# A change to a kernel

A Trainium2 kernel in Tile. Each change is traced through the code before it is run; then its result is given, and at the end why.

## The inputs

From the reference program:

~~~python
D_MODEL = 1024
BATCH = 1
SEQ = 512
DEPTH = 1
D_MIX = D_MODEL
DIFF_WIDTH = D_MIX // 2
DIFF_HEADS = 4
DIFF_QK_DIM = 64
DIFF_V_DIM = DIFF_WIDTH // DIFF_HEADS
NSA_WIDTH = D_MIX - DIFF_WIDTH
NSA_HEADS = 8
NSA_HEAD_DIM = NSA_WIDTH // NSA_HEADS
NSA_KV_HEADS = 2
NSA_GROUP = NSA_HEADS // NSA_KV_HEADS
CMP_BLOCK = 32
CMP_STRIDE = 16
CMP_HIDDEN = 256
SEL_BLOCK = 64
SEL_TOPK = 8
N_LOCAL_BLOCKS = 2
FORCE_BONUS = 1000.0
WINDOW = 512
Q_BLOCK = 128
SEL_Q_BLOCK = 32
RMS_EPS = 1e-6
NEG_BIG = -1e30
COL_DIFF_Q = DIFF_HEADS * 2 * DIFF_QK_DIM
COL_DIFF_K = DIFF_HEADS * 2 * DIFF_QK_DIM
COL_DIFF_V = DIFF_WIDTH
COL_DIFF_Z = DIFF_WIDTH
COL_NSA_Q = NSA_WIDTH
COL_NSA_KV = 6 * NSA_KV_HEADS * NSA_HEAD_DIM
COL_NSA_Z = NSA_WIDTH
COL_NSA_GATE = 3 * NSA_HEADS
IN_COLS = COL_DIFF_Q + COL_DIFF_K + COL_DIFF_V + COL_DIFF_Z + COL_NSA_Q + COL_NSA_KV + COL_NSA_Z + COL_NSA_GATE
D_CONV = 512
CONV_K = 3
N_HEADS = 8
HEAD_DIM = 64
D_ATTN = N_HEADS * HEAD_DIM
N_IDX_HEADS = 8
def setup_inputs(seed=0):
    out = dict(first_inputs(seed))
    for name, value in second_inputs(seed + 1).items():
        if name != "x":
            out[name + "_2"] = value
    return out
def setup_inputs(seed=0):
    import zlib
    import numpy as np
    out = dict(_drawn_inputs(seed))
    spreads = {}
    factors = {'norm_g': 2.673,
     'diff_q_norm_g': 4.71,
     'diff_k_norm_g': 5.756,
     'diff_lambda_q1': 34.09,
     'diff_lambda_k2': 3.112,
     'diff_subln_g': 4.824,
     'nsa_q_norm_g': 8.0,
     'nsa_k_norm_g': 8.0,
     'cmp_pos': 3.667,
     'cmp_b1': 8.0,
     'g_mix_2': 2.696,
     'b_gate_2': 8.0,
     'g_ffn_2': 11.792,
     'g_final_2': 7.745,
     'rel_bias_2': 3.434}
    for name, (base, spread) in spreads.items():
        noise = np.random.default_rng([zlib.crc32(name.encode()), seed]).standard_normal(out[name].shape)
        drawn = base * np.exp(spread * noise) if base else spread * noise
        out[name] = __import__('jax').numpy.asarray(drawn.astype(out[name].dtype))
    for name, factor in factors.items():
        out[name] = (out[name] * factor).astype(out[name].dtype)
    return out
~~~

## The kernel

This version passes the check below. Parts that the changes do not touch are left out, as marked.

~~~python
import contextlib
import heapq
import math
import concourse.bass as bass
import concourse.tile as tile
from concourse import mybir
from concourse.masks import make_identity
F32 = mybir.dt.float32
F32R = mybir.dt.float32r
AF = mybir.ActivationFunctionType
OP = mybir.AluOpType
AX = mybir.AxisListType.X
P = 128
# ... lines 14 to 21 left out
LAG = {"hid": 6000, "qr": 7500, "kr": 4000, "q": 6000, "k": 11000, "nk": 9500, "i": 6500, "h": 8000, "pc": 7500, "od": 4000, "or": 3000}
FILL = {"b": 900, "c0": 1200, "c1": 2800, "d0": 2000, "d1": 2000, "d2": 500, "d3": 100, "i": 1100, "n0": 1000, "n1": 600, "n2": 1000, "n3": 5100, "t": 1900}
WAHEAD, LOADS, DNS = 3, 6, 4000.0
# ... lines 25 to 35 left out
BUFS = {"k8": 13, "k4": 16, "k2": 19, "kh": 4, "sm": 28}
def span(i):
    return (i + 1) * P
class Kernel:
# ... lines 40 to 51 left out
        self.after = None
# ... lines 53 to 63 left out
    def t(self, cls, shape, dt=F32, name="w"):
        return self.pool.tile(shape, dt, name=name, tag=cls, bufs=BUFS[cls])
# ... lines 66 to 80 left out
    def defer(self, ns, fn, tag=None):
        heapq.heappush(self.pending, (self.clock + ns, self.serial, tag, fn))
        self.serial += 1
    def flush(self, tag=None):
        was, self.busy = self.busy, True
        while True:
            due = [e for e in self.pending if tag is None or e[2] == tag]
            if not due:
                break
            e = min(due, key=lambda e: e[:2])
            self.pending.remove(e)
            heapq.heapify(self.pending)
            e[3]()
        self.busy = was
# ... lines 95 to 118 left out
        while self.tails if fn is None else fn in self.tails:
# ... lines 120 to 128 left out
    def ensure(self, *tags):
        for tag in tags:
            while tag not in self.done:
                assert self.step() or tag in self.done, tag
            self.drain(tag) if DRAIN else self.flush(tag)
# ... lines 134 to 153 left out
    def unit(self, srcs, nk, n, cls="k4", ns=5160.0):
        self.units.append((srcs, nk, n, cls, ns))
    def _load(self):
        srcs, nk, n, cls, _ = self.units[self.loaded]
        raw = self.t(cls, [P, nk, n], F32, "raw")
        for c0, ap in srcs:
            self.nc.sync.dma_start(raw[:, :, c0:c0 + ap.shape[-1]], ap)
        self.raws[self.loaded] = raw
        self.loaded += 1
    def _split(self):
        _, nk, n, cls, _ = self.units[self.split]
        raw = self.raws.pop(self.split)
        hi = self.t(cls, [P, nk, n], F32R, "whi")
        lo = self.t(cls, [P, nk, n], F32R, "wlo")
        self.nc.scalar.copy(hi, raw)
        every = POOL[self.phase]
        (self.nc.gpsimd if every and self.split % every == 0 else self.nc.vector).tensor_tensor(
            lo, raw, hi.bitcast(F32), op=OP.subtract)
# ... lines 172 to 189 left out
def krows(w, k0, nk, c0, n):
    return w[k0 * P:(k0 + nk) * P, c0:c0 + n].rearrange("(k p) n -> p k n", p=P)
# ... lines 192 to 203 left out
def build(tc, pool, psum, dram, h):
    nc = tc.nc
    K = Kernel(tc, pool, psum, dram, h)
    t, ps, defer, tick = K.t, K.ps, K.defer, K.tick
    V, A, G = nc.vector, nc.scalar, nc.gpsimd
# ... lines 209 to 212 left out
    wg, wu, wd = h["w_ffn_gate_2"][0], h["w_ffn_up_2"][0], h["w_ffn_down_2"][0]
# ... lines 214 to 220 left out
    def copy(eng, o, i):
        if eng is A:
            A.copy(o, i)
        else:
            eng.tensor_copy(o, i)
# ... lines 226 to 231 left out
    def gen_ii(tag, lhs, w, cols, n, parts, evac, packed=True, wr=None, beside=(), cls="k4", ns=5160.0):
        for k0, nk in parts:
            srcs, c = [], 0
            for c0, m in cols:
                srcs.append((c, krows(w, (wr or 0) + k0, nk, c0, m)))
                c += m
            K.unit(srcs, nk, n, cls, ns)
            for piece in beside:
                piece.load()
        per = 2 if packed else 1
        def gen():
            banks = None
            for pi, (k0, nk) in enumerate(parts):
# ... lines 245 to 248 left out
                for tt in range(NT):
                    a, bank = tt % per, banks[tt // per]
                    for k in range(nk):
                        K.mm3(bank[:, a, :], lhs(k0 + k, tt), (wh[:, k, :], wl[:, k, :]),
# ... lines 253 to 261 left out
    def gen_i(tag, rhs, w, tiles, evac, nk=8, base=0):
        per = 8 // nk
        groups = [tiles[a:a + per] for a in range(0, len(tiles), per)]
        for grp in groups:
            c0 = base + grp[0] * P
            K.unit([(0, krows(w, 0, nk, c0, P * len(grp)))], nk, P * len(grp))
# ... lines 268 to 282 left out
    def gen_tt(tag, lhs, w, nk, evac, per=1, cls="k4"):
        blocks = parts_of(nk, per)
        for k0, n in blocks:
            K.unit([(0, krows(w[0], w[1] + k0, n, 0, D))], n, D, cls)
        def gen():
            held = [K.take() for _ in blocks]
            for tt in range(NT):
                banks = [ps([P, T], name="acc") for _ in range(2)]
                for c in range(2):
                    s = slice(c * T, (c + 1) * T)
                    for (k0, n), (wh, wl) in zip(blocks, held):
                        for k in range(n):
                            K.mm3(banks[c], lhs(k0 + k, tt), (wh[:, k, s], wl[:, k, s]),
                                  k0 + k == 0, k0 + k == nk - 1)
# ... lines 297 to 329 left out
    def lhs_of(name):
        def f(k, tt):
            a = S[name]
            if K.pending:
                K.flush((name, tt))
# ... lines 335 to 337 left out
    def rhs_of(name):
        def f(k):
            a = S[name]
            for tt in range(NT if K.pending else 0):
                K.flush((name, tt))
            return a[0][k // 4][:, k % 4, :], a[1][k // 4][:, k % 4, :]
        return f
    xin = [t("k4", [P, D], F32, "xt") for _ in range(NT)]
    gB1 = t("k4", [P, D], F32, "gB")
# ... lines 347 to 379 left out
    def constants():
# ... lines 381 to 393 left out
        for c, nm in enumerate(("q1", "k1", "q2", "k2")):
            nc.sync.dma_start(lmb[:, c, :], bcast(h["diff_lambda_" + nm][0], 64))
# ... lines 396 to 404 left out
        V.tensor_scalar(maskc, dist, 0.0, NEG, op0=OP.is_gt, op1=OP.mult)
# ... lines 406 to 408 left out
        V.tensor_scalar(cmask, cmask, 0.0, NEG, op0=OP.is_gt, op1=OP.mult)
        V.tensor_scalar(rowok, rowok, 31.0, None, op0=OP.is_ge)
# ... lines 411 to 422 left out
    def relative_rows():
        nc.sync.dma_start(rbT, h["rel_bias_2"].rearrange("b h -> h b"))
        rel = t("k4", [P, 640], F32, "rel")[0:8]
# ... lines 426 to 446 left out
    def cls(n):
        return "k4" if n > 4 else "k2"
    def pair_split(src, n):
        q = t(cls(n), [P, n, 2, 64], F32R, "qs")
        A.copy(q[:, :, 0, :], src)
        V.tensor_sub(q[:, :, 1, :], src, f32(q[:, :, 0, :]))
# ... lines 453 to 460 left out
    def heads_T(src, n, t0, put, wait, tag):
        def go():
            for a in range(n):
                for eng, dst, srcs in put(a):
# ... lines 465 to 467 left out
                    copy(eng, dst[:, :, (t0 + a) * P:(t0 + a + 1) * P], f32(pt))
            tick()
        defer(wait, go, tag)
    def q_evac(dst, qrow, extra=None):
        def evac(t0, n, bank):
# ... lines 473 to 478 left out
            def go():
# ... lines 480 to 483 left out
                heads_T(qs, n, t0, lambda a: [(A, S[dst], [qs[:, 4 * a + c] for c in range(4)])], LAG["q"], dst)
            defer(LAG["qr"], go, dst)
        return evac
    def dk_evac(u):
        def evac(t0, n, bank):
            view = bank.rearrange("p a (c d) -> p (a c) d", d=64)
            r = head_rms(view, 8)
            R = t("k2", [P, 8, 64], F32, "R")
            G.tensor_tensor(R, GD[:, None, :].to_broadcast([P, 8, 64]), r[:, :, None].to_broadcast([P, 8, 64]),
                            op=OP.mult)
            def go():
# ... lines 495 to 497 left out
                heads_T(None, n, t0, lambda a: [(A, S["dKd%d" % u], [kh[:, 4 * a + c] for c in range(4)]),
                                                (V, S["dKl%d" % u], [kl[:, 4 * a + c] for c in range(4)])],
                        LAG["k"], "dk%d" % u)
            defer(LAG["kr"], go, "dk%d" % u)
# ... lines 502 to 511 left out
        V.tensor_scalar(ex, ex, 1.0, None, op0=OP.add)
        V.reciprocal(gates[:, tt, :], ex)
    def softmax_rows(sc, bias, scale, n, z):
        p = t("k2", [P, T], F32, "p")
        nm = sm(1)
        V.tensor_tensor_reduce(out=p[:, :n], in0=sc[:, :n], in1=bias, scale=-scale, scalar=3e38,
                               op0=OP.add, op1=OP.min, accum_out=nm)
        S["exp"] = A.activation(p[:, :n], p[:, :n], AF.Exp, scale=-1.0, bias=nm, accum_out=z).ins
        return p
    def new_PT():
        return ([t("k4", [P, 2, T], F32R, "PTa") for _ in range(2)],
                [t("k2", [P, 2, 256], F32R, "PTb") for _ in range(2)])
    def probs_T(p, i, PT):
# ... lines 525 to 531 left out
        for src, (dh, dl) in pieces:
            A.copy(dh, src)
            V.tensor_sub(dl, src, f32(dh))
# ... lines 535 to 569 left out
    held, spread_heads = [], [0]
    def diff_head(hd, fill):
# ... lines 572 to 574 left out
        def finish():
            if "dv%d" % u not in K.done:
                return defer(1000, finish, "diff")
# ... lines 578 to 584 left out
            def sums():
# ... lines 586 to 592 left out
                def spread():
                    if "dz" not in K.done:
                        return defer(1000, spread, "diff")
# ... lines 596 to 606 left out
                defer(LAG["or"], spread, "diff")
                tick()
            defer(LAG["od"], sums, "diff")
        for i in range(NT):
# ... lines 611 to 625 left out
            def go(i=i, p=pp[0], tail=tail):
# ... lines 627 to 631 left out
                if i == NT - 1:
                    defer(LAG2, finish, "diff")
            defer(LAG1 + 1000, go, "diff")
# ... lines 635 to 639 left out
    for u in range(2):
        for nm in ("dQ%d", "dKd%d", "dKl%d", "nQ%d", "nK%d"):
            MAKE[nm % u] = lambda: t("k8", [P, 4, T], F32R, "qk")
        MAKE["dV%d" % u] = lambda: t("k8", [P, 2, 4, 256], F32R, "dV")
    for nm in ("dz", "nz"):
        MAKE[nm] = lambda: t("k8", [P, 4, T], F32, "z")
# ... lines 646 to 649 left out
    def nv_make():
        return t("k4", [P, 2, 4, P], F32R, "nV")
    def nkv_evac(g):
        MAKE["nV%d" % g] = nv_make
        def evac(t0, n, bank):
            kv = bank.rearrange("p a (b v d) -> p (a b) v d", v=2, d=64)
            r = head_rms(kv[:, :, 0, :], 4)
            R = t("k2", [P, 2, 2, 64], F32, "R")
# ... lines 658 to 664 left out
            def go():
# ... lines 666 to 668 left out
                heads_T(None, n, t0, lambda a: [(A, S["nK%d" % g], [kh[:, 2 * a], kh[:, 2 * a + 1],
                                                                   kl[:, 2 * a], kl[:, 2 * a + 1]])],
                        LAG["nk"], "nkv%d" % g)
            defer(LAG["kr"], go, "nkv%d" % g)
        return evac
    KC = K.const([P, 64], "KC")
    def cmp_evac(m, o):
# ... lines 676 to 682 left out
        def go():
            Af = t("k4", [P, 16, 2, 32], F32, "Af")
# ... lines 685 to 696 left out
        defer(6000, go, "cmp")
    class Compress:
        def __init__(self, v):
            self.v, self.loaded, self.k0 = v, 0, 0
        def load(self):
            if self.loaded < 16:
                K.unit([(0, krows(cw1[self.v], self.loaded, 4, 0, 256))], 4, 256, ns=860.0)
                self.loaded += 4
        def step(self):
            k0, v = self.k0, self.v
            if k0 >= 16:
                return
            if k0 == 0:
                K.flush("cmp")
# ... lines 711 to 713 left out
            for k in range(4):
                a = At[:, k0 + k].rearrange("p l c -> p (l c)")
                K.mm(self.bank, a, wh[:, k, :], k0 + k == 0, False)
                K.mm(self.bank, a, wl[:, k, :], False, k0 + k == 15)
            self.k0 += 4
            if self.k0 == 16:
                H = t("k2", [P, 256], F32, "H")
                A.copy(H, self.bank)
                def go():
# ... lines 723 to 733 left out
                    if v:
                        defer(LAG["hid"], cmp_finish, "hid")
                defer(LAG["hid"], go, "hid")
            tick()
    def cmp_finish():
        for v in range(2):
# ... lines 740 to 744 left out
            if v == 0:
# ... lines 746 to 761 left out
                defer(2500, go, "kc")
            else:
# ... lines 764 to 770 left out
                def split():
                    VB = t("k4", [P, 8, P], F32R, "VB")
# ... lines 773 to 775 left out
                defer(5000, split, "vb")
            tick()
    def cmp_attention(g):
        st = {}
        def rows(tt):
# ... lines 781 to 785 left out
            nm, z = sm(4), sm(4)
            for c in range(4):
                V.tensor_tensor_reduce(out=s[:, c, :], in0=sc[:, c, :], in1=cmask[:, tt, :],
                                       scale=-2.0 ** -(4 * g + c + 1), scalar=3e38, op0=OP.add, op1=OP.min,
                                       accum_out=nm[:, c:c + 1])
            for c in range(4):
                A.activation(s[:, c, :], s[:, c, :], AF.Exp, scale=-1.0, bias=nm[:, c:c + 1],
# ... lines 793 to 812 left out
            defer(LAG["pc"], go, "pc%d" % g)
            tick()
        return rows
    def nsa_pair(j, fill, beside=None):
        g = j // 2
        st = {}
        def finish(item):
# ... lines 820 to 825 left out
            def close():
                second = "og" in st
                if "rows%d" % g not in K.done or second and "nz" not in K.done:
                    return defer(1000, close, "nsa")
                K.flush("pc%d" % g)
                K.flush("vb")
# ... lines 832 to 844 left out
        for item in range(4):
# ... lines 846 to 850 left out
            for i in range(NT):
# ... lines 852 to 861 left out
                def go(i=i, p=p, item=item, tail=tail):
# ... lines 863 to 867 left out
                    if i == NT - 1:
                        defer(LAG2, lambda item=item: finish(item), "nsa")
                defer(LAG1, go, "nsa")
# ... lines 871 to 878 left out
    def X_load(src):
        a = [t("k8", [P, NT, T], F32, "X") for _ in range(2)]
        for c in range(2):
            nc.sync.dma_start(a[c], src[:, c * T:(c + 1) * T].rearrange("(a p) n -> p a n", p=P))
# ... lines 883 to 908 left out
    def gain(name):
        g = t("k4", [P, D], F32, "gB")
        nc.sync.dma_start(g, bcast(h[name][0] if name != "g_final_2" else h[name], D))
        return g
    for nm in ("g_mix_2", "g_ffn_2", "g_final_2"):
        MAKE[nm] = lambda nm=nm: gain(nm)
    def next_norm(gname, tag, store=None):
        def evac(tt, banks):
# ... lines 917 to 920 left out
            defer(LAG["h"], lambda: put_hT(xn, tt, S[tag]), (tag, tt))
# ... lines 922 to 939 left out
    for nm in ORDER.split():
        nm, _, b = nm.partition(":")
        makers[nm](**({"beside": [cmp[int(v)] for v in b]} if b else {}))
    ends = {"d": ("diff", "oTd", 0), "n": ("nsa", "oTn", 4)}
    final = SEQ[-2]
    early = "d" if final == "n" else "n"
    K.after, nm, k0 = ends[early]
    for c0 in range(0, D, 256):
        gen_ii("%s%d" % (nm, c0), pair_lhs(nm), w_out, [(c0, 256)], 256, [(0, 4)], add_X(c0), wr=k0)
    K.after, nm, k0 = ends[final]
    gen_tt("wo", pair_lhs(nm), (w_out, k0), 4, next_norm("g_mix_2", "h2", X_store))
# ... lines 951 to 953 left out
    for u in range(2):
        for nm in ("iQ%d", "bQ%d"):
            MAKE[nm % u] = lambda: t("k8", [P, 4, T], F32R, "qk")
    for nm in ("iK", "bK"):
        MAKE[nm] = lambda: t("k4", [P, 2, T], F32R, "bK")
# ... lines 959 to 961 left out
    def i_evac(u):
        def evac(tt, n, bank):
            qs = pair_split(bank[:, 0, 0:256].rearrange("p (c d) -> p c d", d=64), 4)
            heads_T(None, 1, tt, lambda a: [(A, S["iQ%d" % u], [qs[:, c] for c in range(4)])], LAG["i"], "idx")
            if u == 0:
                kh, kl = dup_split(bank[:, :, 256:320], 1)
                heads_T(None, 1, tt, lambda a: [(V, S["iK"], [kh[:, 0], kl[:, 0]])], LAG["i"], "idx")
# ... lines 969 to 971 left out
    def bq_evac(u):
        def evac(tt, n, bank):
            src = bank[:, 0, 0:256].rearrange("p (c d) -> p c d", d=64)
            qs = t("k2", [P, 4, 2, 64], F32R, "qs")
            A.activation(qs[:, :, 0, :], src, AF.Copy, scale=0.125)
            V.scalar_tensor_tensor(qs[:, :, 1, :], src, 0.125, f32(qs[:, :, 0, :]), op0=OP.mult, op1=OP.subtract)
            heads_T(None, 1, tt, lambda a: [(A, S["bQ%d" % u], [qs[:, c] for c in range(4)])], LAG["i"], "bq")
            if u == 0:
                kh, kl = dup_split(bank[:, :, 256:320], 1)
                heads_T(None, 1, tt, lambda a: [(V, S["bK"], [kh[:, 0], kl[:, 0]])], LAG["i"], "bq")
            else:
                v = S["bV"]
                A.copy(v[:, tt, 0:64], bank[:, 0, 256:320])
                V.tensor_sub(v[:, tt, 64:P], bank[:, 0, 256:320], f32(v[:, tt, 0:64]))
        return evac
    MAKE["yc"] = lambda: [t("k8", [P, 4, T], F32R, "yc") for _ in range(2)]
    for c in range(4):
        MAKE["sg%d" % c] = lambda: t("k8", [P, 4, T], F32, "sg")
    def conv_evac(m, o):
        kind, c = m // 4, m % 4
        if kind == 1:
            S["cc"] = t("k2", [P, T], F32, "cc")
            A.copy(S["cc"], o)
        elif kind == 2:
            u = t("k2", [P, T], F32, "cu")
            V.tensor_tensor(u, o, S["cc"], op=OP.mult)
            y = t("k2", [P, T], F32, "cy")
            w = [vec[:, 16 + 4 * k + c:17 + 4 * k + c] for k in range(3)]
            A.activation(y, u, AF.Copy, scale=w[2])
            V.scalar_tensor_tensor(y[:, 1:], u[:, :T - 1], w[1], y[:, 1:], op0=OP.mult, op1=OP.add)
            V.scalar_tensor_tensor(y[:, 2:], u[:, :T - 2], w[0], y[:, 2:], op0=OP.mult, op1=OP.add)
            S["cy"] = y
        else:
            y = S["cy"]
            V.tensor_tensor(y, o, y, op=OP.mult)
            yh, yl = [a[:, c, :] for a in S["yc"]]
            A.copy(yh, y)
            V.tensor_sub(yl, y, f32(yh))
    def gate_evac(m, o):
        sg = S["sg%d" % (m // 4)][:, m % 4, :]
        if m < 8:
            S["sig"] = A.activation(sg, o, AF.Sigmoid, bias=vec[:, m:m + 1]).ins
        else:
            A.copy(sg, o)
    def ya_evac(m, o):
        sg = S["sg%d" % (m // 4)][:, m % 4, :]
        V.tensor_tensor(sg, o, sg, op=OP.mult)
    MAKE["m"] = lambda: [[t("k8", [P, 4, T], F32R, "mg") for _ in range(2)] for _ in range(2)]
    def yb_evac(m, o):
        mg = t("k2", [P, T], F32, "mg1")
        V.tensor_tensor(mg, o, S["sg%d" % (2 + m // 4)][:, m % 4, :], op=OP.mult)
        G.tensor_tensor(mg, mg, S["sg%d" % (m // 4)][:, m % 4, :], op=OP.add)
        mh, ml = [a[m // 4][:, m % 4, :] for a in S["m"]]
        A.copy(mh, mg)
        V.tensor_sub(ml, mg, f32(mh))
    def rhs4(name):
        def f(k):
            return S[name][0][:, k, :], S[name][1][:, k, :]
        return f
    K.after = None
    gen_ii("idx0", h2l, w_in2, [(2176, 256), (2688, 64)], 320, thirds, i_evac(0), packed=False)
    gen_ii("idx1", h2l, w_in2, [(2432, 256), (2752, 8)], 264, thirds, i_evac(1), packed=False)
    gen_ii("bq0", h2l, w_in2, [(1536, 256), (2048, 64)], 320, thirds, bq_evac(0), packed=False)
    gen_ii("bq1", h2l, w_in2, [(1792, 256), (2112, 64)], 320, thirds, bq_evac(1), packed=False)
    gen_i("conv", h2r, w_in2, [4, 8, 0, 5, 9, 1, 6, 10, 2, 7, 11, 3], conv_evac)
    gen_i("ga", h2r, w_in2, list(range(8)), gate_evac, base=2760)
    gen_i("ya", rhs4("yc"), wa, list(range(8)), ya_evac, nk=4)
    gen_i("gb", h2r, w_in2, list(range(8, 16)), gate_evac, base=2760)
    K.after = "dsa"
    MAKE["at"] = lambda: [t("k8", [P, 4, T], F32R, "at") for _ in range(2)]
    gen_i("yb", rhs4("at"), wb, list(range(8)), yb_evac, nk=4)
    for c0 in range(0, D, 256):
        gen_ii("wo2%d" % c0, lhs_of("m"), w_out2, [(c0, 256)], 256, [(0, 4)], add_X(c0))
    m_lhs = lhs_of("m")
    gen_tt("wo2", lambda k, tt: m_lhs(k + 4, tt), (w_out2, 4), 4, lambda tt, banks: rows_evac(tt, banks))
    K.after = None
    doubles = list(range(11))
    chunks = [(0, 2)] + [(f, 4) for f in range(2, 22, 4)]
    def final_evac(tt, banks):
        halves = add_rows(tt, banks)
        o = rms_rows(halves, S["g_final_2"], True)
        for c in range(2):
            nc.sync.dma_start(out[tt * P:(tt + 1) * P, c * T:(c + 1) * T], o[c])
    def act_make():
        return [t("k8", [P, 4, T], F32R, "act") for _ in range(2)]
    for f0, nf in chunks:
        MAKE["act%d" % f0] = act_make
        lhs = pair_lhs("act%d" % f0)
        K.after = "full%d" % f0
        if f0 + nf < 22:
            for c0 in range(0, D, 256):
                gen_ii("dn%d_%d" % (f0, c0), lhs, wd, [(c0, 256)], 256, parts_of(nf, 2), add_X(c0), wr=f0,
                       cls="k2", ns=DNS)
        else:
            gen_tt("dn", lhs, (wd, f0), nf, final_evac)
    def split_of(src, eng, name, early):
        if early:
            both = t("k8", [P, 2, 4, 256], F32R, name + "h")
            hi, lo = both[:, 0], both[:, 1]
        else:
            hi, lo = t("k4", [P, 4, 256], F32R, name + "h"), t("k4", [P, 4, 256], F32R, name + "l")
        A.copy(hi, src)
        eng.tensor_tensor(lo, src, f32(hi), op=OP.subtract)
        return hi, lo
    class Pair:
        def __init__(self, d):
            self.d, self.w, self.b, self.raw = d, {}, {}, None
            self.prepared = 0
        def load(self):
            if self.raw is None:
                self.raw = {}
                for nm, w, k0 in (("11", wg, 0), ("21", wg, 4), ("12", wu, 0), ("22", wu, 4)):
                    r = self.raw[nm] = t("k4", [P, 4, 256], F32, "raw")
                    nc.sync.dma_start(r, krows(w, k0, 4, self.d * 256, 256))
        def prepare(self, upto):
            steps = ("1", "2", "6", "5", "7", "4", "3")
            self.load()
            R = self.raw
            while self.prepared <= upto and self.prepared < 7:
                n = steps[self.prepared]
                if n == "1":
                    src = R["11"]
                elif n == "2":
                    src = R["21"]
                elif n == "6":
                    self.t1, self.t2 = [t("k4", [P, 4, 256], F32, "sum") for _ in range(2)]
                    V.tensor_tensor(self.t1, R["12"], R["11"], op=OP.subtract)
                    V.tensor_tensor(self.t2, R["22"], self.t1, op=OP.subtract)
                    src = self.t2
                elif n == "5":
                    src = self.t1
                elif n == "7":
                    V.tensor_tensor(R["12"], R["12"], R["22"], op=OP.subtract)
                    src = R["12"]
                elif n == "4":
                    V.tensor_tensor(R["21"], R["21"], self.t2, op=OP.subtract)
                    src = R["21"]
                else:
                    src = R["22"]
                self.w[n] = split_of(src, V, "w", self.d == 0 and n in "12")
                self.prepared += 1
        def product(self, n, bank, first):
            wh, wl = self.w.pop(n)
            a = S["hA" + {"1": "11", "2": "12", "3": "S4", "4": "22", "5": "S1", "6": "S2", "7": "S3"}[n]]
            for f in range(2):
                for k in range(4):
                    s = slice(f * P, (f + 1) * P)
                    K.mm3(bank[:, f, :], (wh[:, k, s], wl[:, k, s]), (a[:, 0, k, :], a[:, 1, k, :]),
                          first and f == 0 and k == 0, True)
            tick()
        def keep(self, bank):
            s = t("k2", [P, 2, 256], F32, "part")
            A.copy(s, bank)
            return s
        def add(self, bank, part):
            s = t("k2", [P, 2, 256], F32, "gu")
            V.tensor_tensor(s, bank, part, op=OP.add)
            return s
        def close(self, c, gate, up):
            f0 = next(a for a, n in chunks if a <= 2 * self.d < a + n)
            act, r = S["act%d" % f0], 2 * self.d - f0
            sg = gate if c == 0 else t("k2", [P, 2, 256], F32, "sl")
            A.activation(sg, gate, AF.Silu)
            V.tensor_tensor(sg, up, sg, op=OP.mult)
            hi, lo = [a[:, r:r + 2, c * 256:(c + 1) * 256] for a in act]
            A.copy(hi, sg)
            V.tensor_sub(lo, sg, f32(hi))
        def step(self, n):
            b = self.b
            if n in "125":
                b[n] = ps([P, 2, 256], name="acc")
                self.product(n, b[n], True)
            if n == "1":
                self.p1 = self.keep(b["1"])
            elif n == "2":
                self.gate0 = self.add(b["2"], self.p1)
            elif n == "6":
                self.product(n, b["1"], False)
                self.u2 = self.keep(b["1"])
            elif n == "7":
                self.product(n, b["1"], False)
                u3 = self.keep(b["1"])
                self.up1 = self.add(b["5"], u3)
            elif n == "4":
                self.product(n, b["1"], False)
                self.close(1, b["1"], self.up1)
            elif n == "3":
                self.product(n, b["5"], False)
                self.close(0, self.gate0, self.add(b["5"], self.u2))
# ... lines 1161 to 1166 stand in the diff
            blocks = [("11", xn[0]), ("12", xn[1])]
        else:
            x0 = rows3[c]
            s = [t("k2", [P, T], F32, "xs") for _ in range(4)]
            V.tensor_tensor(s[0], xn[0], xn[1], op=OP.add)
            V.tensor_tensor(s[1], s[0], x0[0], op=OP.subtract)
            V.tensor_tensor(s[2], xn[0], x0[0], op=OP.subtract)
            V.tensor_tensor(s[3], x0[1], s[1], op=OP.subtract)
            blocks = [("S2", s[1]), ("S1", s[0]), ("S3", s[2]), ("22", xn[1]), ("S4", s[3])]
        for nm, src in blocks:
            pt = ps([P, 4, P], name="pt")
            for k in range(4):
                K.tr(pt[:, k, :], src[:, k * P:(k + 1) * P], identF)
            hi, lo = [S["hA" + nm][:, a, :, c * P:(c + 1) * P] for a in range(2)]
            A.copy(hi, pt)
# ... lines 1182 to 1191 stand in the diff
            plan += [(d, n) for n in "2657"] + ([(d + 1, "1")] if d + 1 < 11 else []) + [(d, "4"), (d, "3")]
        need = [(d, "1265743".index(n)) for d, n in plan]
# ... lines 1194 to 1202 stand in the diff
                pairs[need[a][0]].prepare(need[a][1])
            for a in range(j, min(j + LOADS, len(plan))):
                pairs[plan[a][0]].load()
            if n not in "12":
                for tt in range(2, NT):
                    K.flush(("h3", tt))
            pairs[d].step(n)
            if n == "3":
                K.done.update("full%d" % f0 for f0, nf in chunks if f0 + nf == 2 * d + 2 and d < 10)
            while went < int(due[j] + 1e-6) and K.step():
                went += 1
        K.done.add("full18")
    K.prefetch(1)
    x_load(2)
    K.prefetch(2)
    x_load(3)
    K.prefetch(3)
    for tt in range(NT):
        halves = [xin[tt][:, 0:T], xin[tt][:, T:D]]
        xn = rms_rows(halves, gB1, BOTH)
        if tt == 0:
            K._split()
        put_hT(xn, tt, S["hT"])
        if tt:
            K.step()
    constants()
    K.ensure("dQ0", "dk0")
    def compressed(g):
        if g == 0:
            K.ensure(*[b.split(":")[0] for b in ORDER.split() if ":" in b])
            K.drain("hid")
            K.drain("kc")
        rows = cmp_attention(g)
        for tt in range(NT):
            rows(tt)
            K.fill(FILL["c%d" % g])
        K.done.add("rows%d" % g)
    needs = {"d0": ("dQ0", "dk0"), "d2": ("dQ1", "dk1"), "n0": ("nQ0", "nkv0"), "n2": ("nQ1", "nkv1")}
    jobs = SEQ.split()
    left = [job for job in jobs if job[0] == early]
    for job in jobs:
        kind, c = job[0], int(job[1])
        K.ensure(*needs.get(job, ()))
        K.phase = kind
        if kind == "d":
            diff_head(c, FILL[job])
        else:
            nsa_pair(c, FILL[job], None if c % 2 else lambda: compressed(c // 2))
        if kind == early:
            left.remove(job)
        elif left == []:
            left = None
            K.ensure(early + "z")
            if early == "d":
                K.ensure("dv1")
            K.flush(ends[early][0])
            K.done.add(ends[early][0])
    K.drain()
    K.done.add(ends[final][0])
    K.ensure("wo")
    def index_scores(i, fill):
        n = span(i)
        acc = t("k2", [P, T], F32, "acc")
        for hd in range(8):
            sc = scores(S["iQ%d" % (hd // 4)][:, hd % 4, i * P:(i + 1) * P], S["iK"][:, 0], S["iK"][:, 1], n)
            r = t("k2", [P, T], F32, "r")
            A.activation(r[:, :n], sc, AF.Relu)
            V.scalar_tensor_tensor(acc[:, :n], r[:, :n], iws[:, i, hd:hd + 1],
                                   maskc[:, T - n:] if hd == 0 else acc[:, :n], op0=OP.mult, op1=OP.add)
            tick()
            K.fill(fill)
        return acc
    def top_mask(i, acc, fill):
        n = span(i)
        for _ in range(16):
            m8 = sm(8)
            V.max(m8, acc[:, :n])
            V.match_replace(acc[:, :n], m8, acc[:, :n], TAKEN)
            K.fill(fill)
        V.tensor_scalar(S["M"][:, i - 1, :n], acc[:, :n], TAKEN, NEG, op0=OP.not_equal, op1=OP.mult)
    MAKE["M"] = lambda: t("k8", [P, 3, T], F32, "M")
    dsa_steps = [(hd, i) for hd in range(8) for i in range(NT)]
    bias = {}
    def dsa_bias(k):
        if k >= len(dsa_steps):
# ... lines 1288 to 1297 left out
    def dsa_head(hd, fill):
# ... lines 1299 to 1308 left out
                V.tensor_sub(S["at"][1][:, hd // 2, :], S["ob"], f32(S["at"][0][:, hd // 2, :]))
        for i in range(NT):
# ... lines 1311 to 1322 left out
            def go(i=i, p=p, tail=tail):
# ... lines 1324 to 1328 left out
                if i == NT - 1:
                    defer(LAG2, finish)
            defer(LAG1, go)
            tick()
            K.fill(fill)
    K.phase = "i"
# ... lines 1335 to 1339 left out
    K.phase = "t"
# ... lines 1341 to 1343 left out
    K.phase = "b"
# ... lines 1345 to 1355 left out
    K.phase = "f"
# ... lines 1357 to 1366 left out
    with tc.tile_pool(name="sb", bufs=1) as pool, \
# ... lines 1368 to 1386 left out
~~~

## The check

Each version is built for the chip and then run in the instruction-level simulator with its race detector on. The run must end, and the outputs must be finite and agree with the reference within bounds. A version can fail by a data race, a semaphore race, a deadlock, NaN or inf, wrong values, a read of memory that it has not written, or a refusal by the build. The simulator fills memory that was never written with NaN and refuses most reads of bytes that still belong to an earlier tile. Tile gives a tile its slot at its first write; tiles of one tag take their slots in the order in which the code first writes them, while other ready work may be reordered; a deadlock over slots is found when the kernel is built.

## Change 1, to the kernel above

~~~diff
--- before.py
+++ after.py
@@ -1161,6 +1161,7 @@
     for nm in ("11", "12", "22", "S1", "S2", "S3", "S4"):
         MAKE["hA" + nm] = lambda: t("k8", [P, 2, 4, 256], F32R, "hA")
     rows3 = {}
+    pairs = [Pair(d) for d in doubles]
     def put_hA(tt):
         xn, c = rows3[tt], tt % 2
         if tt < 2:
@@ -1182,10 +1183,12 @@
             V.tensor_sub(lo, pt, f32(hi))
             tick()
     def rows_evac(tt, banks):
+        if tt == 0:
+            pairs[0].prepare(1)
+            pairs[1].load()
         rows3[tt] = rms_rows(add_rows(tt, banks), S["g_ffn_2"])
         defer(LAG["h"], lambda: put_hA(tt), ("h3", tt))
     def feed_forward():
-        pairs = [Pair(d) for d in doubles]
         plan = [(0, "1"), (0, "2"), (1, "1"), (1, "2"), (0, "6"), (0, "5"), (0, "7"), (1, "6"), (0, "4"), (0, "3"),
                 (1, "5"), (1, "7"), (2, "1"), (1, "4"), (1, "3")]
         for d in doubles[2:]:
@@ -1194,9 +1197,9 @@
         start, lead = plan.index((0, "3")) + 1, plan.index((2, "3")) + 1
         due = [0.0] * start + [16.0 * (j + 1 - start) / (lead - start) for j in range(start, lead)]
         due += [16.0 + 16.0 * (j + 1 - lead) / 7 for j in range(lead, len(plan))]
-        pairs[0].load()
         for tt in range(2):
             K.flush(("h3", tt))
+        pairs[1].prepare(1)
         went = 0
         for j, (d, n) in enumerate(plan):
             for a in range(j, min(j + WAHEAD, len(plan))):
~~~

### Trace

1. Hunks in order.
 - Hunk 1: `pairs = [Pair(d) for d in doubles]` moves into `build`. The constructor sets Python fields only.
 - Hunk 2: at `tt == 0`, `rows_evac` now calls `pairs[0].prepare(1)` (four `k4` raws, two `k8` splits) and `pairs[1].load()` (four `k4` raws). The old list in `feed_forward` goes.
 - Hunk 3: `pairs[0].load()` goes; `pairs[1].prepare(1)` comes after the two `h3` flushes (four `k4` tiles).

2. Names. `rows_evac` is reached through `lambda tt, banks: rows_evac(tt, banks)`, called only when "wo2" runs, after `build` has bound `pairs`. `feed_forward` reads the same list by closure. `load` is guarded by `if self.raw is None`, so later calls do not reload. `prepare(1)` leaves `prepared` at 2, and the loop `while self.prepared <= upto` continues from "6". Closed.

3. Operands. Raws are `[P, 4, 256]` F32 in SBUF, filled by `nc.sync.dma_start(r, krows(w, k0, 4, self.d * 256, 256))`. `split_of` reads them with `A.copy(hi, src)` and a vector subtract, all SBUF. The data dependencies are Tile's. For d = 0, n = "1" and "2" take the early branch: one `k8` tile of 2·4·256·4 = 8192 bytes each. No PSUM and no new semaphore. Values are the same arithmetic as before.

4. `k8`, 13 slots. At tt = 0: X holds 2, `m` holds 4, the early splits 2, making 8. `put_hA(0)` and `put_hA(1)` add hA11 and hA12, making 10. The others come after `m` has been read out. The early splits end with products "1" and "2". Closed on the printed lines.

5. `k4`, 16 slots, at tt = 0 of "wo2". Call: `gen_tt("wo2", ..., (w_out2, 4), 4, ...)`, with `per=1`. With one-row blocks there are four, and `held = [K.take() for _ in blocks]` keeps four hi/lo pairs of `[P, 1, 1024]`: 8 slots. All are read in every trip `for tt in range(NT)`, so none is free until tt = 3's matmuls.
 Pair 0 raws: 4, total 12. They stay: "11" and "21" are read again in steps "6" and "4", "12" and "22" in "6", "7" and "3".
 Pair 1 raws: 4, total 16. Their first release needs pair 1's later steps.

6. Is there another `k4` tile? The next line is `rms_rows(add_rows(tt, banks), S["g_ffn_2"])`, and `MAKE[nm] = lambda nm=nm: gain(nm)` makes `t("k4", [P, D], F32, "gB")`. No earlier printed use of `S["g_ffn_2"]` exists, so by the printed lines it is made here, as the 17th tile, its write on the same `nc.sync` queue behind the eight raw loads. Lines 1357 to 1366 are left out and could touch it sooner; that is not shown.

7. Is the wait for a 17th slot only a delay? Release candidates:
 - Pair raws: their last readers are in `feed_forward`, whose products need hA, which needs `rows3[0]`, which needs gB. No release.
 - "wo2" weights: freed after tt = 3's matmuls. These need PSUM banks `ps([P, T], name="acc")`, two per tt, eight in all.
 So gB waits for tt = 3's matmuls.

8. Do tt = 3's matmuls wait for gB? `rows_evac(0)` defers `put_hA(0)` by `LAG["h"]` = 8000. One tt is 4 k-blocks × 2 halves through `mm3`; at three passes of 512 columns, near 216 ns each per the Trainium skill's TensorE page, about 5.2 µs. So the deferred call falls due about two trips later, ahead of the acc tiles of tt = 3. It writes `pt = ps([P, 4, P], name="pt")` by transposing `xn`, which is scaled by gB. If acc and pt share a PSUM tag, the acc tiles of tt = 3 have their first write after pt's. Chain: acc(3) after pt(0), pt(0) after xn(0), xn(0) after gB, gB after the weights' release, release after acc(3)'s matmuls. This closes a cycle. The body of `ps`, the tick in `gen_tt` and the `rms_rows` body are left out, so the tag sharing and firing point are inferred.

9. Before the change the count at this point was 8 weights plus gB, 9 of 16, with pair loads only in `feed_forward`. The added eight tiles are what fill the class.

10. Hunk 3. `pairs[1].prepare(1)` adds four split tiles after the weights are used; the old loop reached (1, "1") at j = 0 and (1, "2") at j = 1 through `WAHEAD` = 3, so the need merely moves a little earlier. No new reader or order issue. It closes.

11. Weighing: races, values and operand rules close. The one fault found is the exhausted `k4` class: 8 + 4 + 4 = 16 and then gB, in a chain that leads back to the weights. An earlier touch of the gain in unseen lines would turn it into a mere delay of a raw load. The forecast is a slot deadlock found at build.

Verdict before the run: it deadlocks (chance of passing: 36 in 100).

### Result

The version deadlocked.

~~~text
DeadlockException: Deadlock detected!
Tile gB_8403 (needed by I-8404, InstDMACopy from kernel.py::911) is waiting for a slot of tag 'k4' of pool 'sb' (bufs=16); all of that tag's slots are held by raw_8379, raw_8381, raw_8383, raw_8385, raw_8393, raw_8395, raw_8397, raw_8399, whi_8271, whi_8329, whi_8335, whi_8341, wlo_8272, wlo_8330, wlo_8336, wlo_8342.
If the tiles on a line above must be live at the same time, raise bufs= for their tag or give some of them another tag.
  line 1386, in kernel: with tile.TileContext(nc, schedule_with_timeline_sim=True) as tc:
~~~

## Trying a fix

Steps 5 to 9 found this fault. The message's eight raw tiles are both pairs' raws and its four whi and four wlo tiles are the "wo2" weights: 16 of 16, so gB_8403 has no slot. The repair must write gB first and load pair 1 only once the weights' last readers are issued.

~~~diff
--- before.py
+++ after.py
@@ -1184,8 +1184,9 @@
             tick()
     def rows_evac(tt, banks):
+        rows3[tt] = rms_rows(add_rows(tt, banks), S["g_ffn_2"])
         if tt == 0:
             pairs[0].prepare(1)
+        elif tt == NT - 1:
             pairs[1].load()
-        rows3[tt] = rms_rows(add_rows(tt, banks), S["g_ffn_2"])
         defer(LAG["h"], lambda: put_hA(tt), ("h3", tt))
     def feed_forward():
~~~

At tt = 0 the class holds 8 weights, gB and 4 raws: 13 of 16. At tt = 3 pair 1 makes 17, but all readers of the weights and gB are already issued, so its last raw only waits. Step "6" of pair 0 then reaches 8 raws, 4 splits and 4 new tiles, 16, as before the change. The risk is a k4 tile in left-out lines, or a hidden k8 limit; both look small. Chance of passing: 86 in 100.

The patched version passed the check.

The run confirms that the patched order leaves `gB` a slot, in the simulator and not on a chip; that is a cure. The cause's "must write gB first" is too strong: with pair 1 put off, 8 + 4 leaves `gB` the 13th slot. The other half of that "must" is too strong as well by the printed counts: with `gB` written first and both pairs loaded at `tt == 0`, only pair 1's last raw would be a 17th tile, and no printed reader of the weights needs it. That order was not run. That the readers are "already issued" at the last trip rests on left-out lines of `gen_tt`. Given up is pair 1's load at `tt == 0`, with its overlap with the earlier trips.

## Why change 1 failed

The deciding rule is settled: tiles of one tag are first written in code order, so every `k4` tile after `gB` stands behind it, and a holder whose last reader writes such a tile, or waits for `gB` or such a tile, cannot be freed while `gB` has no slot. Before the change the pair loads stood in `feed_forward`, after "wo2", which left `gB` the 9th of 16 slots. Why the weights' last trip cannot finish without `gB` is not in the message; `put_hA` is the likely path.

On a chip. The build stops while the instructions are being ordered, so no program exists and nothing reaches a chip.

The trace in hindsight. The trace's forecast was right, by the right cause; steps 5 and 6 decided it.

Step 7 is false in its reason, "whose products need hA". Products read splits, not raws. The raws stay because `V.tensor_tensor(self.t1, R["12"], R["11"], op=OP.subtract)` and the later splits write `k4` tiles that come after `gB`. "No release" stands.

The first result settles step 6's doubt: `g_ffn_2` was not loaded sooner, since the waiting DMA is the one in `gain`. Step 8 rested on left-out lines (`ps`, `rms_rows`, the tick) and stays unproved. The patched version's pass shows no second fault behind the first.

To carry over. When loads are moved ahead of a call, count the tag's live tiles there, including any tile that the call makes lazily, and check whether each holder's last reader writes a later tile of that tag or waits, directly or through other work, for one.
